# A change to a kernel

A Trainium2 kernel in raw Bass. Each change is traced through the code before it is run; then its result is given, and at the end why.

## The inputs

From the reference program:

~~~python
D_MODEL = 2048
BATCH = 1
SEQ = 256
DEPTH = 1
DEC_BATCH = 1
DEC_SEQ = 256
PAST_LEN = 128
HEAD_DIM = 128
EPS = 1e-6
QBLOCK = 128
GRID_W = 64
A_GROUPS = ((128, 1), (512, 4), (2048, 16))
A_HEADS_PER_GROUP = 4
A_HEADS = A_HEADS_PER_GROUP * len(A_GROUPS)
A_WIDTH = A_HEADS * HEAD_DIM
A_OUT = A_HEADS_PER_GROUP * HEAD_DIM
ROPE_THETA_A = 500000.0
ROT_A = HEAD_DIM // 4
B_Q_HEADS = 8
B_KV_HEADS = 2
B_Q_WIDTH = B_Q_HEADS * HEAD_DIM
B_KV_WIDTH = B_KV_HEADS * HEAD_DIM
ROPE_THETA_B = 10000.0
AXIAL_HALF = HEAD_DIM // 2
IN_SPLITS = (A_WIDTH, A_WIDTH, A_WIDTH, B_Q_WIDTH, B_KV_WIDTH, B_KV_WIDTH, D_MODEL, D_MODEL)
IN_WIDTH = sum(IN_SPLITS)
PEER_HEADS = 8
PEER_NKEYS = 128
PEER_EXPERTS = PEER_NKEYS * PEER_NKEYS
PEER_QDIM = 256
PEER_TOPK = 16
PEER_CHUNK = 128
kernel_name = "hybrid_dilated_axial_peer_encoder"
_drawn_inputs = setup_inputs
def setup_inputs(seed: int = 0) -> dict:
    key = jax.random.key(seed)
    ks = jax.random.split(key, 16)
    f32 = jnp.float32
    def nrm(k, shape, scale):
        return jax.random.normal(k, shape, f32) * scale
    def gain(k, shape):
        return 1.0 + 0.02 * jax.random.normal(k, shape, f32)
    return {
        "x_prompt": jax.random.normal(ks[0], (BATCH, SEQ, D_MODEL), f32),
        "x_sample": jax.random.normal(ks[1], (DEC_BATCH, DEC_SEQ, D_MODEL), f32),
        "g_mix": gain(ks[2], (DEPTH, D_MODEL)),
        "w_in": nrm(ks[3], (DEPTH, D_MODEL, IN_WIDTH), D_MODEL ** -0.5),
        "qn_a": gain(ks[4], (DEPTH, HEAD_DIM)),
        "kn_a": gain(ks[5], (DEPTH, HEAD_DIM)),
        "qn_b": gain(ks[6], (DEPTH, HEAD_DIM)),
        "kn_b": gain(ks[7], (DEPTH, HEAD_DIM)),
        "w_br_a": nrm(ks[8], (DEPTH, A_OUT, D_MODEL), A_OUT ** -0.5),
        "w_br_b": nrm(ks[9], (DEPTH, B_Q_WIDTH, D_MODEL), B_Q_WIDTH ** -0.5),
        "w_out": nrm(ks[10], (DEPTH, D_MODEL, D_MODEL), D_MODEL ** -0.5),
        "g_ffn": gain(ks[11], (DEPTH, D_MODEL)),
        "w_pq": nrm(ks[12], (DEPTH, D_MODEL, PEER_HEADS * PEER_QDIM), D_MODEL ** -0.5),
        "sub_keys": nrm(ks[13], (DEPTH, PEER_HEADS, 2, PEER_NKEYS, PEER_QDIM // 2), (PEER_QDIM // 2) ** -0.5),
        "u_emb": nrm(ks[14], (DEPTH, PEER_EXPERTS, D_MODEL), D_MODEL ** -0.5),
        "v_emb": nrm(ks[15], (DEPTH, PEER_EXPERTS, D_MODEL), PEER_HEADS ** -0.5),
    }
def setup_inputs(seed=0):
    import zlib
    import numpy as np
    out = dict(_drawn_inputs(seed))
    spreads = {}
    factors = {'g_mix': 5.079, 'qn_a': 7.549, 'kn_a': 6.558, 'qn_b': 8.0, 'kn_b': 8.0, 'g_ffn': 8.0}
    for name, (base, spread) in spreads.items():
        noise = np.random.default_rng([zlib.crc32(name.encode()), seed]).standard_normal(out[name].shape)
        drawn = base * np.exp(spread * noise) if base else spread * noise
        out[name] = __import__('jax').numpy.asarray(drawn.astype(out[name].dtype))
    for name, factor in factors.items():
        out[name] = (out[name] * factor).astype(out[name].dtype)
    return out
~~~

## The kernel

This version passes the check below. Parts that the changes do not touch are left out, as marked.

~~~python
import numpy as np
import concourse.bass as bass
from concourse import mybir
F32 = mybir.dt.float32
F32R = mybir.dt.float32r
BF16 = mybir.dt.bfloat16
U32 = mybir.dt.uint32
ALU = mybir.AluOpType
ACT = mybir.ActivationFunctionType
AX = mybir.AxisListType
P = 128
D = 2048
KC = D // P
TOK = 256
NT = TOK // P
REQ = 2
# ... lines 17 to 20 left out
CT = 512
SK = 2
SPC = KC // SK
RING = 4
# ... lines 25 to 28 left out
GATE_CT = 8
ROT = 16
PH, NKEYS, TOPK = 8, 128, 16
SEL = PH * TOPK
GROUPS = NT * SEL // 8
# ... lines 34 to 39 stand in the diff
N_QK = 9
QK_PAIRS = 5
QK_OPS = 14
SQUARES = 4 * (QK_PAIRS - 1) + NT
N_UNITS = 16
# ... lines 45 to 47 left out
class Counter:
    def __init__(self, sem):
        self.sem, self.n, self.base = sem, 0, 0
    def after(self, eng, ins):
        self.n += 1
        ins.then_inc(self.sem, 1)
        eng.wait_ge(self.sem, self.base + self.n)
def encoder(nc, x, g_mix_b, g_ffn_b, w_in, gains, w_br_a, w_br_b, w_out, w_pq, sub_keys, u_emb, v_emb,
# ... lines 56 to 58 left out
    def at(name, offset, shape, dtype):
        place[name] = nc.alloc_sbuf_tensor_at(name, [P] + shape, dtype, offset=offset)
        return place[name]
    o = base
    ident = at("ident", o, [P], F32); o += 512
# ... lines 64 to 67 left out
    sel_t = at("sel_t", o, [3, TOK], F32)
# ... lines 69 to 79 left out
    R_HT = o; o += 32768
    R_RAW = o; o += 49152
    R_OT = o; o += 24576
    R_W = o; o += 16384
    R_SPLIT = o; o += 19968
    R_H2 = o; o += 16384
    R_ROWS = o; o += 32768
    ht_hi = at("ht_hi", R_HT, [KC, TOK], F32R)
    ht_lo = at("ht_lo", R_HT + 16384, [KC, TOK], F32R)
# ... lines 89 to 106 left out
    w_hi = at("w_hi", R_SPLIT, [2, SK, CT], F32R)
    w_lo = at("w_lo", R_SPLIT + 8192, [2, SK, CT], F32R)
    h2 = [at("h2_0", R_H2, [NT, D], F32), at("h2_1", R_OT, [NT, D], F32)]
    prob = at("prob", R_SPLIT, [2, A_GROUPS * TOK], F32)
    pt = at("pt", R_SPLIT + 6144, [2, 6, TOK], F32)
    rt = at("rt", R_OT, [4, 256], F32)
    sq = at("sq", R_OT + 4096, [4 * 4, DH], F32)
    ss = at("ss", R_OT + 12288, [16], F32)
    root = at("root", R_OT + 12352, [16], F32)
    rs = at("rs", R_OT + 12416, [16], F32)
# ... lines 117 to 123 stand in the diff
    topf = at("topf", R_RAW + 34816, [2 * PH, TOPK], F32)
    cv = at("cv", R_RAW + 35840, [PH, TOPK], F32)
    ci = at("ci", R_RAW + 36352, [PH, TOPK], U32)
    cpart = at("cpart", R_RAW + 36864, [SEL], U32)
    cpf = at("cpf", R_RAW + 37376, [SEL], F32)
    keys = at("keys", R_RAW + 37888, [2, NT, SEL], F32)
# ... lines 130 to 133 left out
    coefs = at("coefs", R_RAW, [HB, TOK], F32)
    c_hi = at("c_hi", R_RAW + 65536, [2, TOK], F32R)
    c_lo = at("c_lo", R_RAW + 67584, [2, TOK], F32R)
    ge = at("ge", R_RAW + 69632, [2, TOK], F32)
# ... lines 138 to 141 left out
    ps = nc.alloc_psum_tensor("ps", [P, 8, 512], F32)
    S = nc.alloc_semaphore
    consts_in = S("consts_in")
    x_in, g_in, xres_in, g2_in, sk_in, y_out, x1_back = (S(n) for n in ("x_in", "g_in", "xres_in", "g2_in", "sk_in", "y_out", "x1_back"))
    w_loaded = [S(f"w_loaded{j}") for j in range(RING)]
    hi_ready, lo_ready, slab_done = S("hi_ready"), S("lo_ready"), S("slab_done")
    acc_free = S("acc_free")
    done = {n: S(f"done_{n}") for n in ("pe", "act", "dve")}
    dve_own, dve_qk_own = S("dve_own"), S("dve_qk_own")
# ... lines 151 to 157 stand in the diff
    sum_ready, mean_ready, root_ready = S("sum_ready"), S("mean_ready"), S("root_ready")
    normed, turned, turn_hi, turn_lo = S("normed"), S("turned"), S("turn_hi"), S("turn_lo")
    eps_ready, squared, rooted, roped, qk_turned, qk_out = (
        S(n) for n in ("eps_ready", "squared", "rooted", "roped", "qk_turned", "qk_out"))
    sc_ready, sc_max, exp_done, p_ready, p_turned, pt_ready, pv_ready, o_hi, o_lo = (
        S(n) for n in ("sc_ready", "sc_max", "exp_done", "p_ready", "p_turned", "pt_ready", "pv_ready", "o_hi", "o_lo"))
    merged, merged_hi = S("merged"), S("merged_hi")
    sk_turned, sk_out, s_ready, s_out, shifted, exped = (S(n) for n in ("sk_turned", "sk_out", "s_ready", "s_out", "shifted", "exped"))
# ... lines 166 to 178 left out
    table_g0 = [[g + 4 * HB * h, g + 4 * HB * h + 2 * HB] for h in range(HALVES)]
# ... lines 180 to 187 left out
    def enter(eng, me, n):
        for other in done:
            if other != me and n:
                eng.wait_ge(done[other], n)
    def leave(eng, me):
        eng.drain().then_inc(done[me], 1)
    block_cm = nc.Block()
    with block_cm as block:
        @block.sync
        def _(sp):
            def load(src, slot, g_):
                if not isinstance(g_, int) or g_ >= RING:
                    sp.wait_ge(lo_ready, g_ - RING + 1)
                sp.dma_start(w[:, slot, :, :], src).then_inc(w_loaded[slot], 16)
            def stream(name, ph):
                view, col0 = w_view[name]
                def pair(i, tiles=None):
                    for c in range(2):
                        for j in range(SPC):
                            g_ = i * (2 * SPC) + (ph["g0"] + SPC * c + j)
# ... lines 208 to 231 left out
            for h in range(HALVES):
                for table, emb in enumerate((u_emb, v_emb)):
                    blocks = emb.rearrange("(b p) d -> p b d", p=P)
# ... lines 235 to 241 left out
        def _(pool):
            pool.wait_ge(consts_in, 96)
            pool.wait_ge(staged, 1)
            def gather(K, j, table):
                pool.wait_ge(used, K * 8 + (8 * GROUPS * table + j + 2))
                pool.tensor_tensor(tick[:, j // 2:j // 2 + 1], iota[:, 0:1], iota[:, 0:1], ALU.add).then_inc(ticked, 1)
                for jj in (j, j + 1):
                    pool.indirect_dma_start(rows[:, jj % ROWS, :], None, (u_emb, v_emb)[table],
                                            bass.IndirectOffsetOnAxis(ap=stage_i[:, jj:jj + 1], axis=0)).then_inc(row_in[jj % ROWS], 16)
# ... lines 251 to 255 left out
        def _(act):
            for dst, src in ((ident[:, :], ident_c), (rope_a[:, :, :, :], rope_a_c), (rope_b[:, :, :, :, :], rope_b_c),
                             (gain[:, :, :], gains), (mask[:, :, :], mask_c), (iota[:, :], iota_c)):
                act.dma_start(dst, src).then_inc(consts_in, 16)
            def split_hi(g_, j):
                act.wait_ge(w_loaded[j % RING], loads(g_, j))
                act.wait_ge(slab_done, g_ + 1)
                act.activation(w_hi[:, j % 2, :, :], w[:, j % RING, :, :], ACT.Copy).then_inc(hi_ready, 1)
            def loads(g_, j):
                return (g_ - (j % RING)) * (16 // RING) + 16
            def stream(ph, evacuate, beside=lambda i, j: None):
# ... lines 267 to 274 left out
                def out(ct, side):
                    act.wait_ge(slab_done, ct * SPC + (ph["g0"] + SPC + 2))
# ... lines 277 to 288 left out
            def normalise(k):
# ... lines 290 to 295 left out
                act.activation(stat[:, 4:6], stat[:, 2:4], ACT.Sqrt).then_inc(root_ready, 1)
                for t in range(NT):
                    for q in range(4):
                        m = k * 8 + t * 4 + q
# ... lines 300 to 305 stand in the diff
                xr = x[r].rearrange("(t p) d -> p t d", p=P)
                yr = y[r].rearrange("(t p) d -> p t d", p=P)
                enter(act, "act", n)
                act.dma_start(xin[:, :, :], xr).then_inc(x_in, 16)
# ... lines 310 to 339 left out
                for u in range(N_QK):
                    act.wait_ge(qk_turned, 9 * r + u + 1)
                    b0 = 4 * (u % 2)
                    if u < 8:
                        act.activation(raw[:, u, :, :], ps[:, b0:b0 + 2, :], ACT.Copy).then_inc(qk_out, 1)
                    else:
                        act.activation(raw[:, u, :, 0:TOK], ps[:, b0, :].rearrange("p (h t) -> p h t", h=2),
                                       ACT.Copy).then_inc(qk_out, 1)
                def exponentials(u):
# ... lines 349 to 352 left out
                    else:
                        b0 = 2 * (u % 2)
# ... lines 355 to 390 left out
                for ct in range(4):
# ... lines 392 to 395 left out
                    act.activation(ht_hi[:, 4 * ct:4 * ct + 4, :], m1[:, :, :], ACT.Copy).then_inc(merged_hi, 1)
# ... lines 397 to 408 left out
                for i in range(2 * ph["pq"]["pairs"] * SPC):
                    split_hi(ph["pq"]["g0"] + i, i % RING)
                    if i % SPC == 3 and i > SPC:
# ... lines 412 to 414 left out
                        act.wait_ge(slab_done, ph["pq"]["g0"] + SPC * (ct + 1) + 2)
                        act.activation(qt[:, 4 * ct:4 * ct + 4, :].rearrange("p a t -> p (a t)"),
                                       ps[:, 2 * (ct % 2):2 * (ct % 2) + 2, :].rearrange("p b c -> p (b c)"),
                                       ACT.Copy).then_inc(acc_free, 1)
                act.wait_ge(slab_done, ph["pq"]["g0"] + SPC * 4 + 2)
                act.activation(qt[:, 12:16, :].rearrange("p a t -> p (a t)"),
                               ps[:, 2:4, :].rearrange("p b c -> p (b c)"), ACT.Copy).then_inc(acc_free, 1)
                for q in range(4):
                    act.wait_ge(sk_turned, 4 * r + q + 1)
                    act.activation(skt[:, 4 * q:4 * q + 4, :].rearrange("p a n -> p (a n)"), ps[:, 4 + q, :],
                                   ACT.Copy).then_inc(sk_out, 1)
                leave(act, "act"); n += 1
                enter(act, "act", n)
                for q in range(8):
                    act.wait_ge(s_ready, 8 * r + q + 1)
                    t, c = q // 4, q % 4
# ... lines 431 to 442 stand in the diff
                enter(act, "act", n)
                if h == 0:
                    act.wait_ge(dots_done, 1)
                    act.activation(coef[:, :, :], dots[:, :, :], ACT.Gelu).then_inc(gelu_done, 1)
# ... lines 447 to 475 stand in the diff
                with act.Fori(0, HB // BODY) as i:
                    for j in range(2 * BODY):
                        split_hi(i * (2 * BODY) + (g0 + j), j)
                        if j % 2 == 0:
                            act.activation(c_hi[:, j // 2 % 2, :],
                                           coefs[:, bass.ds(i * BODY + j // 2, 1), :].rearrange("p a t -> p (a t)"),
                                           ACT.Copy).then_inc(c_hi_ready, 1)
# ... lines 483 to 490 left out
            act.wait_ge(y_out, 16 * (REQ + 1))
            act.wait_ge(y_half, 16 * HALVES)
        @block.vector
        def _(dve):
            own, qk_own = Counter(dve_own), Counter(dve_qk_own)
# ... lines 496 to 500 left out
            def split_lo(g_, j):
                dve.wait_ge(hi_ready, g_ + 1)
                dve.tensor_tensor(w_lo[:, j % 2, :, :], w[:, j % RING, :, :], w_hi[:, j % 2, :, :].bitcast(F32),
                                  ALU.subtract).then_inc(lo_ready, 1)
            def turn(K, j, table, t):
                first = table
                n_ = K * 8 + (8 * GROUPS * first + j)
                if j == 0:
                    dve.wait_ge(copied, K + (GROUPS * first + 1))
                    if table:
                        dve.wait_ge(used, n_ + ROWS)
                        dve.tensor_copy(stage_d[:, :], coef[:, :, :].rearrange("p t k -> p (t k)")[:, bass.ds(K * 8, 8)]).then_inc(copied, 1)
                        dve.wait_ge(copied, K + (GROUPS * first + 2))
                row = rows[:, j % ROWS, :]
                dve.wait_ge(row_in[j % ROWS], K * (16 * 8 // ROWS) + (16 * 8 // ROWS * GROUPS * first + 16 * (j // ROWS + 1)))
                if table == 0:
                    dve.tensor_tensor_reduce(out=row, in0=row, in1=h2[0][:, t, :], scale=1.0, scalar=0.0, op0=ALU.mult,
                                             op1=ALU.add, accum_out=stage_d[:, j:j + 1]).then_inc(used, 1)
                else:
                    dve.wait_ge(used, n_ + ROWS)
                    dve.scalar_tensor_tensor(acc[:, t, :], row, stage_d[:, j:j + 1], acc[:, t, :],
                                             ALU.mult, ALU.add).then_inc(used, 1)
                if j in (3, 7):
                    h = j // 4
                    dve.wait_ge(ticked, K * 4 + (4 * GROUPS * first + 2 * h + 2))
                    dve.tensor_copy(stage_i[:, 4 * h:4 * h + 4],
                                    eidx[:, bass.ds(K * 8 + (8 * GROUPS * table + 8 + 4 * h), 4)])
# ... lines 528 to 533 stand in the diff
                    for _ in range(m):
                        turn(taken[0] // 8, taken[0] % 8, 0, taken[0] // SEL)
                        taken[0] += 1
            def stream(ph, r):
                k0 = taken[0] // 8
# ... lines 539 to 551 left out
            def normalise(k, src, dst):
                dve.wait_ge(sum_ready, NT * (k + 1))
                dve.tensor_scalar(stat[:, 2:4], stat[:, 0:2], 1.0 / D, EPS, ALU.mult, ALU.add).then_inc(mean_ready, 1)
# ... lines 555 to 557 left out
                for t in range(NT):
                    dve.scalar_tensor_tensor(dst[:, t, :], src[:, t, :], stat[:, 6 + t:7 + t], gvec[:, :],
                                             ALU.mult, ALU.mult).then_inc(normed, 1)
                for t in range(NT):
                    for q in range(4):
                        dve.wait_ge(turn_hi, k * 8 + t * 4 + q + 1)
                        dve.tensor_tensor(ht_lo[:, 4 * q:4 * q + 4, t * P:(t + 1) * P],
                                          ps[:, 4 + q, :].rearrange("p (k t) -> p k t", k=4),
                                          ht_hi[:, 4 * q:4 * q + 4, t * P:(t + 1) * P].bitcast(F32),
                                          ALU.subtract).then_inc(turn_lo, 1)
            n = 0
            dve.wait_ge(consts_in, 96)
            for r in range(REQ):
# ... lines 571 to 576 left out
                k0 = taken[0] // 8
# ... lines 578 to 584 left out
                def norm_step(i, j, tiles, rotation):
# ... lines 586 to 592 left out
                    if 0 <= c < tiles:
                        for h in range(heads):
                            v = tile_of(i, c)[:, t, h * DH:(h + 1) * DH]
                            k = (c * NT + t) * heads + h
                            ins = dve.scalar_tensor_tensor(v, v, rs[:, k:k + 1], gain[:, rotation(c)[0], :], ALU.mult, ALU.mult)
# ... lines 598 to 611 left out
                def rotate_a(v, heads):
                    v = v.rearrange("p t (h d) -> p t h d", d=DH)
                    cs = [rope_a[:, k, :, :].unsqueeze(2).to_broadcast([P, NT, heads, ROT]) for k in range(2)]
                    rotate(v[:, :, :, 0:ROT], v[:, :, :, ROT:2 * ROT], cs[0], cs[1],
                           lambda k: rt[:, k, 0:NT * heads * ROT].rearrange("p (t h d) -> p t h d", h=heads, d=ROT))
                def rotate_b(v, heads):
                    for t in range(NT):
                        vt = v[:, t, 0:heads * DH].rearrange("p (h s d) -> p h s d", s=2, d=64)
                        cs = [rope_b[:, k, t, :, :].unsqueeze(1).to_broadcast([P, heads, 2, 32]) for k in range(2)]
# ... lines 621 to 624 left out
                with dve.Fori(1, A_GROUPS + 1) as i:
                    per = QK_OPS
# ... lines 627 to 636 left out
                def maxima(u):
                    dve.wait_ge(sc_ready, N_UNITS * r + u + 1)
                    b0 = 2 * (u % 2)
# ... lines 640 to 679 left out
                for ct in range(4):
# ... lines 681 to 684 left out
                    for side in range(2):
                        dve.wait_ge(slab_done, ph["branch"]["g0"] + BR_SLABS * ct + (BR_A, BR_SLABS)[side] + 2)
                        if ct and side == 0:
                            dve.wait_ge(merged_hi, 4 * r + ct)
                        dve.tensor_tensor((m1, m2)[side][:, :, :].rearrange("p a t -> p (a t)"),
                                          ps[:, 2 * side:2 * side + 2, :].rearrange("p b c -> p (b c)"),
                                          sg[:, KC * side + 4 * ct:KC * side + 4 * ct + 4, :].rearrange("p a t -> p (a t)"),
                                          ALU.mult).then_inc(acc_free, 1)
# ... lines 693 to 700 left out
                def residual(ct):
                    dve.wait_ge(slab_done, ph["out"]["g0"] + SPC * (ct + 1) + 2)
# ... lines 703 to 714 left out
                stream(ph["pq"], r)
                leave(dve, "dve"); n += 1
                enter(dve, "dve", n)
                if r == 0:
                    own.after(dve, dve.memset(eidx[:, 2 * NT * SEL:], 0))
# ... lines 720 to 742 stand in the diff
                    own.after(dve, dve.tensor_tensor(
# ... lines 744 to 756 stand in the diff
                            own.after(dve, dve.tensor_scalar(cpart[:, :], cflat, 15, None, ALU.bitwise_and))
# ... lines 758 to 772 stand in the diff
                    own.after(dve, dve.reciprocal(gsum[:, :], gsum[:, :]))
                    own.after(dve, dve.tensor_tensor(gv, gv, gsum[:, :].unsqueeze(2).to_broadcast([P, PH, TOPK]), ALU.mult))
                if r == 1:
                    dve.drain().then_inc(sel_ready, 1)
                else:
# ... lines 778 to 780 left out
            dve.wait_ge(copied, GROUPS + 1)
            dve.drain().then_inc(dots_done, 1)
            for h in range(HALVES):
                enter(dve, "dve", n)
                if h == 0:
                    dve.wait_ge(gelu_done, 1)
# ... lines 787 to 793 stand in the diff
                        dve.tensor_tensor(match1[:, c, :, :], iota[:, HB * h:HB * h + HB].unsqueeze(1).to_broadcast([P, SPAN, HB]),
                                          sel_t[:, 0, span].unsqueeze(2).to_broadcast([P, SPAN, HB]),
                                          ALU.is_equal).then_inc(matched, 1)
                        dve.tensor_tensor(pick2[:, c, :, :], iota[:, :].unsqueeze(1).to_broadcast([P, SPAN, NKEYS]),
                                          sel_t[:, 1, span].unsqueeze(2).to_broadcast([P, SPAN, NKEYS]), ALU.is_equal)
                        dve.wait_ge(matched, i * 8 + (TOK // SPAN * h + j + 1))
# ... lines 800 to 840 stand in the diff
                for t in range(NT):
                    for c in range(4):
                        ins = dve.tensor_tensor(total[:, t, c * CT:(c + 1) * CT], ps[:, 4 * t + c, :], total[:, t, c * CT:(c + 1) * CT], ALU.add)
                ins.then_inc(total_done, 1)
                leave(dve, "dve"); n += 1
            dve.drain().then_inc(acc_done, 1)
        @block.tensor
        def _(pe):
# ... lines 849 to 855 stand in the diff
                for part, (wt, other) in enumerate(((w_hi, hi), (w_hi, lo), (w_lo, hi))):
                    if part == 0:
                        pe.wait_ge(hi_ready, g_ + 1)
                    if part == 2:
                        pe.wait_ge(lo_ready, g_ + 1)
                    for kk in range(SK):
                        k = ks + kk
                        start = first and part == 0 and kk == 0
                        stop = last and part == 2 and kk == SK - 1
                        if form == "rows":
                            for t in range(NT):
                                ins = pe.matmul(ps[:, b0 + t, :], other[:, k, t * P:(t + 1) * P], wt[:, j % 2, kk, :],
                                                start=start, stop=stop)
                        else:
                            for q in range(4):
                                ins = pe.matmul(ps[:, b0 + q // 2, (q % 2) * TOK:(q % 2 + 1) * TOK],
                                                wt[:, j % 2, kk, q * P:(q + 1) * P], other[:, k, :],
                                                start=start and q % 2 == 0, stop=stop, skip_group_check=True)
                ins.then_inc(slab_done, 1)
                return ins
# ... lines 876 to 884 left out
            def normalise(k, src):
                for t in range(NT):
                    pe.wait_ge(normed, k * NT + t + 1)
                    for q in range(4):
                        if t:
                            pe.wait_ge(turn_lo, k * 8 + q + 1)
# ... lines 891 to 896 stand in the diff
                enter(pe, "pe", n)
                normalise(2 * r, x1)
                leave(pe, "pe"); n += 1
                enter(pe, "pe", n)
# ... lines 901 to 904 left out
                for u in range(N_QK):
# ... lines 906 to 908 left out
                    b0 = 4 * (u % 2)
# ... lines 910 to 915 left out
                def scores(u):
                    uu = N_UNITS * r + u
                    b0 = 2 * (u % 2)
# ... lines 919 to 988 left out
                enter(pe, "pe", n)
                for q in range(8):
                    t, c = q // 4, q % 4
                    for k in range(4):
                        ins = pe.matmul(ps[:, q, k * P:(k + 1) * P], qt[:, 4 * c + k, t * P:(t + 1) * P], skt[:, 4 * c + k, :],
# ... lines 994 to 1005 stand in the diff
            for h in range(HALVES):
                enter(pe, "pe", n)
# ... lines 1008 to 1014 stand in the diff
                                                start=(k == 0), stop=(k == 1))
# ... lines 1016 to 1050 stand in the diff
                for k in range(8):
                    pe.matmul(ps[:, k, :], zeros[:, 0:P], zeros[:, :], start=True, stop=True)
                with pe.Fori(0, HB // BODY) as i:
                    for j in range(2 * BODY):
                        c, b = j % 2, j // 2
                        for part, (cf, wt) in enumerate(((c_hi, w_hi), (c_lo, w_hi), (c_hi, w_lo))):
                            if part == 0:
                                pe.wait_ge(hi_ready, i * (2 * BODY) + (g0 + j + 1))
                                pe.wait_ge(c_hi_ready, i * BODY + (HB * h + b + 1))
                            if part == 1:
                                pe.wait_ge(c_lo_ready, i * BODY + (HB * h + b + 1))
                            if part == 2:
                                pe.wait_ge(lo_ready, i * (2 * BODY) + (g0 + j + 1))
# ... lines 1064 to 1067 left out
                        ins.then_inc(slab_done, 1)
                leave(pe, "pe"); n += 1
                enter(pe, "pe", n); leave(pe, "pe"); n += 1
def kernel(**inputs):
# ... lines 1072 to 1079 left out
    def table(pos, dim, theta):
        inv = np.float32(theta) ** (-(np.arange(0, dim, 2, dtype=np.float32) / np.float32(dim)))
        ang = pos.astype(np.float32)[:, None] * inv[None, :].astype(np.float32)
        return np.stack([np.cos(ang), np.sin(ang)]).astype(np.float32)
# ... lines 1084 to 1101 left out
~~~

## The check

Each version is built for the chip and then run in the instruction-level simulator with its race detector on. The run must end, and the outputs must be finite and agree with the reference within bounds. A version can fail by a data race, a semaphore race, a deadlock, NaN or inf, wrong values, a read of memory that it has not written, or a refusal by the build. The simulator fills memory that was never written with NaN and refuses most reads of bytes that still belong to an earlier tile.

## Change 1, to the kernel above

~~~diff
--- before.py
+++ after.py
@@ -34,6 +34,8 @@
 HALVES, HB = 2, NKEYS // 2
 BODY = 8
 SPAN = 8
+EARLY = HB // 2
+G_TURNS, U_TURNS, V_TURNS = TOK // SPAN, (48, 80), 48
 NEG = -1.0e30
 LOWEST = -3.0e38
 TILE_ORDER = (0, 3, 1, 4, 2, 5, 9, 10, 11, 6, 7, 8)
@@ -117,7 +119,7 @@
     rtmp = at("rtmp", R_OT + 12480, [16], F32)
     ust = at("ust", R_SPLIT + 19296, [N_UNITS, 8], F32)
     s = at("s", R_OT, [NT, 2 * PH, NKEYS], F32)
-    cand = at("cand", R_SPLIT, [PH, TOPK * TOPK], F32)
+    cand = at("cand", R_RAW + 40960, [PH, TOPK * TOPK], F32)
     eq = at("eq", R_OT + 16384, [PH * TOPK, TOPK], F32)
     topv = at("topv", R_RAW + 32768, [2 * PH, TOPK], F32)
     topi = at("topi", R_RAW + 33792, [2 * PH, TOPK], U32)
@@ -151,7 +153,7 @@
     used, copied, staged = S("used"), S("copied"), S("staged")
     ticked, acc_done, x1_in1 = S("ticked"), S("acc_done"), S("x1_in1")
     zero_ready, sel_ready, sel_turned, sel_out = S("zero_ready"), S("sel_ready"), S("sel_turned"), S("sel_out")
-    picks_free = S("picks_free")
+    picks_free, weighed = S("picks_free"), S("weighed")
     matched, picks_ready, spread = S("matched"), S("picks_ready"), S("spread")
     u_turned, a_free, c_made, c_hi_ready, c_lo_ready, total_done, y_half = (
         S(n) for n in ("u_turned", "a_free", "c_made", "c_hi_ready", "c_lo_ready", "total_done", "y_half"))
@@ -300,6 +302,27 @@
                         act.wait_ge(turned, m + 1)
                         act.activation(ht_hi[:, 4 * q:4 * q + 4, t * P:(t + 1) * P],
                                        ps[:, 4 + q, :].rearrange("p (k t) -> p k t", k=4), ACT.Copy).then_inc(turn_hi, 1)
+            def u_blocks(h, b0, count, late):
+                g0 = table_g0[h][0] + 2 * b0
+                def activate(b, par):
+                    act.wait_ge(slab_done, b * 2 + (g0 + 2 + 2))
+                    if late:
+                        act.wait_ge(c_made, b + (HB * h + b0 - EARLY + 1))
+                        out = ge[:, par, :]
+                    else:
+                        out = coefs[:, bass.ds(b + b0, 1), :].rearrange("p a t -> p (a t)")
+                    act.activation(out, ps[:, 4 + par, 0:TOK], ACT.Gelu).then_inc(a_free, 1)
+                def blocks(i, first=False):
+                    for j in range(2 * BODY):
+                        act.wait_ge(u_turned, i * (2 * BODY) + (2 * (HB * h + b0) + j + 1))
+                        act.wait_ge(slab_done, i * (2 * BODY) + (g0 + j + 1))
+                        act.activation(w_hi[:, j % 2, :, :], ps[:, 2 * (j % 2):2 * (j % 2) + 2, :], ACT.Copy).then_inc(hi_ready, 1)
+                        if j % 2 == 0 and not (first and j == 0):
+                            activate(i * BODY + (j // 2 - 1), (j // 2 - 1) % 2)
+                blocks(0, True)
+                with act.Fori(1, count // BODY) as i:
+                    blocks(i)
+                activate(count - 1, 1)
             n = 0
             for r in range(REQ):
                 ph = phases[r]
@@ -431,12 +454,15 @@
                     act.activation(s[:, t, 4 * c:4 * c + 4, :].rearrange("p a n -> p (a n)"), ps[:, q, :],
                                    ACT.Copy).then_inc(s_out, 1)
                 for t in range(NT):
+                    if r == 1:
+                        early = EARLY // NT
+                        u_blocks(0, early * t, early, 0)
                     act.wait_ge(shifted, NT * r + t + 1)
                     act.activation(gsel[r][:, t, :], gsel[r][:, t, :], ACT.Exp).then_inc(exped, 1)
                 if r == 1:
                     act.wait_ge(sel_turned, 1)
-                    act.activation(sel_t[:, 0:2, :].rearrange("p a t -> p (a t)"), ps[:, 0, :], ACT.Copy)
-                    act.activation(sel_t[:, 2, :], ps[:, 1, 0:TOK], ACT.Copy)
+                    act.activation(sel_t[:, 0:2, :].rearrange("p a t -> p (a t)"), ps[:, 6, :], ACT.Copy)
+                    act.activation(sel_t[:, 2, :], ps[:, 7, 0:TOK], ACT.Copy)
                 leave(act, "act"); n += 1
             yr = [y[r].rearrange("(t p) d -> p t d", p=P) for r in range(REQ)]
             for h in range(HALVES):
@@ -447,29 +473,16 @@
                     act.dma_start(acc[:, :, :], yr[0]).then_inc(x1_back, 16)
                 else:
                     act.wait_ge(y_half, 16)
-                with act.Fori(0, TOK // 16) as i:
+                k0 = 0 if h else EARLY
+                with act.Fori(0, TOK // (2 * SPAN)) as i:
                     for c in range(2):
-                        act.wait_ge(picks_free, i * 2 + (TOK // 8 * h + c + 3))
-                        act.activation(coefs[:, :, bass.ds(i * 16 + 8 * c, 8)],
-                                       ps[:, c, :].rearrange("p (m k) -> p k m", m=8), ACT.Copy).then_inc(spread, 1)
+                        act.wait_ge(picks_free, i * 2 + (TOK // SPAN * h + c + 3))
+                        act.activation(coefs[:, k0:, bass.ds(i * (2 * SPAN) + SPAN * c, SPAN)],
+                                       ps[:, c, :].rearrange("p (m k) -> p k m", m=SPAN)[:, k0:, :], ACT.Copy).then_inc(spread, 1)
                 leave(act, "act"); n += 1
                 enter(act, "act", n)
-                g0 = table_g0[h][0]
-                def activate(b, par):
-                    act.wait_ge(slab_done, b * 2 + (g0 + 2 + 2))
-                    act.wait_ge(c_made, b + (HB * h + 1))
-                    act.activation(ge[:, par, :], ps[:, 4 + par, 0:TOK], ACT.Gelu).then_inc(a_free, 1)
-                def blocks(i, first=False):
-                    for j in range(2 * BODY):
-                        act.wait_ge(u_turned, i * (2 * BODY) + (2 * HB * h + j + 1))
-                        act.wait_ge(slab_done, i * (2 * BODY) + (g0 + j + 1))
-                        act.activation(w_hi[:, j % 2, :, :], ps[:, 2 * (j % 2):2 * (j % 2) + 2, :], ACT.Copy).then_inc(hi_ready, 1)
-                        if j % 2 == 0 and not (first and j == 0):
-                            activate(i * BODY + (j // 2 - 1), (j // 2 - 1) % 2)
-                blocks(0, True)
-                with act.Fori(1, HB // BODY) as i:
-                    blocks(i)
-                activate(HB - 1, 1)
+                b0 = 0 if h else EARLY
+                u_blocks(h, b0, HB - b0, 1)
                 leave(act, "act"); n += 1
                 enter(act, "act", n)
                 g0 = table_g0[h][1]
@@ -528,6 +541,18 @@
                 if j == 7 and table == 0:
                     dve.wait_ge(used, n_ + ROWS + 1)
                     dve.tensor_copy(dots[:, :, :].rearrange("p t k -> p (t k)")[:, bass.ds(K * 8, 8)], stage_d[:, :]).then_inc(copied, 1)
+            def split_turned(g_, j):
+                dve.wait_ge(hi_ready, g_ + 1)
+                dve.tensor_tensor(w_lo[:, j % 2, :, :], ps[:, 2 * (j % 2):2 * (j % 2) + 2, :],
+                                  w_hi[:, j % 2, :, :].bitcast(F32), ALU.subtract).then_inc(lo_ready, 1)
+            early_slabs = [0]
+            def beside(r, m=1):
+                for _ in range(m if r == 1 else 0):
+                    j = early_slabs[0]
+                    split_turned(table_g0[0][0] + j, j)
+                    if j % 4 != 3:
+                        turns(1, 1)
+                    early_slabs[0] += 1
             taken = [0]
             def turns(r, m):
                 if r == 1:
@@ -720,23 +745,17 @@
                 for t in range(NT):
                     dve.wait_ge(s_out, 8 * r + 4 * t + 4)
                     def top16(values, val, idx, m):
-                        for k in range(m):
-                            ins = dve.max(val(k)[:, 0:8], values(k))
-                        own.after(dve, ins)
-                        turns(r, 3)
-                        for k in range(m):
-                            dve.max_index(idx(k)[:, 0:8], val(k)[:, 0:8], values(k))
-                        turns(r, 3)
-                        for k in range(m):
-                            ins = dve.match_replace(values(k), val(k)[:, 0:8], values(k), LOWEST)
-                        own.after(dve, ins)
-                        for k in range(m):
-                            ins = dve.max(val(k)[:, 8:16], values(k))
-                        own.after(dve, ins)
-                        for k in range(m):
-                            ins = dve.max_index(idx(k)[:, 8:16], val(k)[:, 8:16], values(k))
-                        own.after(dve, ins)
-                        turns(r, 3)
+                        def each(step):
+                            for k in range(m):
+                                ins = step(k)
+                                if k % (m // 2) == m // 2 - 1:
+                                    beside(r)
+                            own.after(dve, ins)
+                        each(lambda k: dve.max(val(k)[:, 0:8], values(k)))
+                        each(lambda k: dve.max_index(idx(k)[:, 0:8], val(k)[:, 0:8], values(k)))
+                        each(lambda k: dve.match_replace(values(k), val(k)[:, 0:8], values(k), LOWEST))
+                        each(lambda k: dve.max(val(k)[:, 8:16], values(k)))
+                        each(lambda k: dve.max_index(idx(k)[:, 8:16], val(k)[:, 8:16], values(k)))
                     top16(lambda k: s[:, t, k, :], lambda k: topv[:, k, :], lambda k: topi[:, k, :], 2 * PH)
                     own.after(dve, dve.tensor_copy(topf[:, :, :], topi[:, :, :]))
                     pairs_v = topv[:, :, :].rearrange("p (h c) k -> p h c k", c=2)
@@ -744,13 +763,14 @@
                         cand[:, :, :].rearrange("p h (a b) -> p h a b", a=TOPK),
                         pairs_v[:, :, 0, :].unsqueeze(3).to_broadcast([P, PH, TOPK, TOPK]),
                         pairs_v[:, :, 1, :].unsqueeze(2).to_broadcast([P, PH, TOPK, TOPK]), ALU.add))
+                    beside(r, 2)
                     top16(lambda k: cand[:, k, :], lambda k: cv[:, k, :], lambda k: ci[:, k, :], PH)
                     dve.tensor_tensor(gsel[r][:, t, :].rearrange("p (h k) -> p h k", h=PH), cv[:, :, :],
                                       cv[:, :, 0:1].to_broadcast([P, PH, TOPK]), ALU.subtract).then_inc(shifted, 1)
                     cflat = ci[:, :, :].rearrange("p h k -> p (h k)")
                     pairs_i = topf[:, :, :].rearrange("p (h c) k -> p h c k", c=2)
+                    beside(r)
                     for c in range(2):
-                        turns(r, 3)
                         if c == 0:
                             own.after(dve, dve.tensor_scalar(cpart[:, :], cflat, 4, None, ALU.logical_shift_right))
                         else:
@@ -758,15 +778,19 @@
                         own.after(dve, dve.tensor_copy(cpf[:, :], cpart[:, :]))
                         own.after(dve, dve.tensor_tensor(eq[:, :, :], cpf[:, :].unsqueeze(2).to_broadcast([P, SEL, TOPK]),
                                                          iota[:, 0:TOPK].unsqueeze(1).to_broadcast([P, SEL, TOPK]), ALU.is_equal))
+                        beside(r, 1)
                         eqh = eq[:, :, :].rearrange("p (h k) a -> p h k a", h=PH)
                         own.after(dve, dve.tensor_tensor(eqh, eqh, pairs_i[:, :, c, :].unsqueeze(2).to_broadcast([P, PH, TOPK, TOPK]),
                                                          ALU.mult))
+                        beside(r, 2)
                         own.after(dve, dve.tensor_reduce(keys[:, c, t, :], eq[:, :, :], AX.X, ALU.add))
+                        beside(r)
                     if r == 0:
                         own.after(dve, dve.scalar_tensor_tensor(esum[:, :], keys[:, 0, t, :], float(NKEYS), keys[:, 1, t, :], ALU.mult, ALU.add))
                         for table in range(2):
                             k = (NT * table + t) * SEL
                             own.after(dve, dve.tensor_copy(eidx[:, k:k + SEL], esum[:, :]))
+                    beside(r, (EARLY * 2 // NT) * (t + 1) - early_slabs[0])
                     dve.wait_ge(exped, NT * r + t + 1)
                     gv = gsel[r][:, t, :].rearrange("p (h k) -> p h k", h=PH)
                     own.after(dve, dve.tensor_reduce(gsum[:, :], gv, AX.X, ALU.add))
@@ -787,7 +811,8 @@
                     own.after(dve, dve.tensor_tensor(coef[:, :, :], coef[:, :, :], gsel[0][:, :, :], ALU.mult))
                     own.after(dve, dve.tensor_copy(weight_split[:, 0, :], sel_t[:, 2, :]))
                     own.after(dve, dve.tensor_tensor(weight_split[:, 1, :], sel_t[:, 2, :], weight_split[:, 0, :].bitcast(F32), ALU.subtract))
-                with dve.Fori(0, TOK // (8 * SPAN)) as i:
+                    dve.wait_ge(x1_back, 16)
+                def spans(i, first=False):
                     for j in range(8):
                         c, span = j % 2, bass.ds(i * (8 * SPAN) + SPAN * j, SPAN)
                         dve.wait_ge(picks_free, i * 8 + (TOK // SPAN * h + j + 1))
@@ -800,41 +825,56 @@
                         dve.tensor_tensor(pick1[:, c, :, :, :], match1[:, c, :, :].unsqueeze(1).to_broadcast([P, 2, SPAN, HB]),
                                           weight_split[:, :, span].bitcast(F32).unsqueeze(3).to_broadcast([P, 2, SPAN, HB]),
                                           ALU.mult).then_inc(picks_ready, 1)
+                        if h == 0:
+                            if not (first and j == 0):
+                                weigh_early(i * 8 + (j - 1), 1 - c)
+                            turn(i, j, 1, 0)
+                def weigh_early(span, c):
+                    dve.wait_ge(picks_free, span + 3)
+                    cs = coefs[:, 0:EARLY, bass.ds(span * SPAN, SPAN)]
+                    dve.tensor_tensor(cs, cs, ps[:, c, :].rearrange("p (m k) -> p k m", m=SPAN)[:, 0:EARLY, :], ALU.mult).then_inc(weighed, 1)
+                if h == 0:
+                    spans(0, True)
+                    with dve.Fori(1, TOK // (8 * SPAN)) as i:
+                        spans(i)
+                    weigh_early(TOK // SPAN - 1, 1)
+                else:
+                    with dve.Fori(0, TOK // (8 * SPAN)) as i:
+                        spans(i)
+                leave(dve, "dve"); n += 1
+                def table(K0, rounds, count, n_turns, slab):
+                    per, per_turns = 2 * count // rounds, n_turns // rounds
+                    with dve.Fori(0, rounds) as i:
+                        k = 0
+                        for j in range(per):
+                            slab(i, per // 2, j)
+                            while k < (j + 1) * per_turns // per:
+                                turn(i * (per_turns // 8) + (K0 + k // 8), k % 8, 1, h)
+                                k += 1
+                enter(dve, "dve", n)
+                b0 = 0 if h else EARLY
+                K1 = GROUPS // HALVES * h + (0 if h else G_TURNS // 8)
+                def weigh(b, par):
+                    dve.wait_ge(a_free, b + (HB * h + b0 + 3))
+                    cb = coefs[:, bass.ds(b + b0, 1), :].rearrange("p a t -> p (a t)")
+                    dve.tensor_tensor(cb, cb, ge[:, par, :], ALU.mult).then_inc(c_made, 1)
+                def u_slab(i, blocks, j):
+                    split_turned(i * (2 * blocks) + (table_g0[h][0] + 2 * b0 + j), j)
+                    if j % 2 and j > 1:
+                        weigh(i * blocks + (j // 2 - 1), (j // 2 - 1) % 2)
+                    if j == 2 * blocks - 1:
+                        weigh(i * blocks + j // 2, j // 2 % 2)
+                table(K1, 2, HB - b0, U_TURNS[h], u_slab)
                 leave(dve, "dve"); n += 1
                 enter(dve, "dve", n)
-                g0 = table_g0[h][0]
-                if h == 0:
-                    dve.wait_ge(x1_back, 16)
-                def weigh(b, par):
-                    dve.wait_ge(a_free, b + (HB * h + 3))
-                    cb = coefs[:, bass.ds(b, 1), :].rearrange("p a t -> p (a t)")
-                    dve.tensor_tensor(cb, cb, ge[:, par, :], ALU.mult).then_inc(c_made, 1)
-                def blocks(i, first=False):
-                    for j in range(2 * BODY):
-                        dve.wait_ge(hi_ready, i * (2 * BODY) + (g0 + j + 1))
-                        dve.tensor_tensor(w_lo[:, j % 2, :, :], ps[:, 2 * (j % 2):2 * (j % 2) + 2, :],
-                                          w_hi[:, j % 2, :, :].bitcast(F32), ALU.subtract).then_inc(lo_ready, 1)
-                        if j % 2:
-                            if not (first and j == 1):
-                                weigh(i * BODY + (j // 2 - 1), (j // 2 - 1) % 2)
-                            turn(i + 2 * BODY * h, j // 2, 1, h)
-                blocks(0, True)
-                with dve.Fori(1, HB // BODY) as i:
-                    blocks(i)
-                weigh(HB - 1, 1)
-                leave(dve, "dve"); n += 1
-                enter(dve, "dve", n)
-                g0 = table_g0[h][1]
-                with dve.Fori(0, HB // BODY) as i:
-                    for j in range(2 * BODY):
-                        split_lo(i * (2 * BODY) + (g0 + j), j)
-                        if j % 2 == 0:
-                            dve.wait_ge(c_hi_ready, i * BODY + (HB * h + j // 2 + 1))
-                            dve.tensor_tensor(c_lo[:, j // 2 % 2, :],
-                                              coefs[:, bass.ds(i * BODY + j // 2, 1), :].rearrange("p a t -> p (a t)"),
-                                              c_hi[:, j // 2 % 2, :].bitcast(F32), ALU.subtract).then_inc(c_lo_ready, 1)
-                        else:
-                            turn(i + (2 * BODY * h + BODY), j // 2, 1, h)
+                def v_slab(i, blocks, j):
+                    split_lo(i * (2 * blocks) + (table_g0[h][1] + j), j)
+                    if j % 2 == 0:
+                        dve.wait_ge(c_hi_ready, i * blocks + (HB * h + j // 2 + 1))
+                        dve.tensor_tensor(c_lo[:, j // 2 % 2, :],
+                                          coefs[:, bass.ds(i * blocks + j // 2, 1), :].rearrange("p a t -> p (a t)"),
+                                          c_hi[:, j // 2 % 2, :].bitcast(F32), ALU.subtract).then_inc(c_lo_ready, 1)
+                table(K1 + U_TURNS[h] // 8, 2, HB, V_TURNS, v_slab)
                 leave(dve, "dve"); n += 1
                 enter(dve, "dve", n)
                 dve.wait_ge(x1_in1, 16 * (h + 1))
@@ -849,7 +889,7 @@
             pe.wait_ge(consts_in, 96)
             pe.sem_inc(slab_done, 2)
             pe.sem_inc(acc_free, 2)
-            for sem in (picks_free, spread, a_free, c_made):
+            for sem in (picks_free, spread, weighed, a_free, c_made):
                 pe.sem_inc(sem, 2)
             def slab(g_, j, ks, form, lhs, b0, first, last):
                 hi, lo = lhs
@@ -891,6 +931,36 @@
                         for c in range(4):
                             ins = pe.transpose(ps[:, 4 + q, c * P:(c + 1) * P], src[:, t, (4 * q + c) * P:(4 * q + c + 1) * P], ident[:, :])
                         ins.then_inc(turned, 1)
+            def u_blocks(h, b0, count):
+                g0 = table_g0[h][0] + 2 * b0
+                def turn_block(G, j):
+                    pe.wait_ge(w_loaded[j % RING], (G + (g0 - j % RING)) * (16 // RING) + 16)
+                    pe.wait_ge(lo_ready, G + (g0 - 1))
+                    for k in range(8):
+                        ins = pe.transpose(ps[:, 2 * (j % 2) + k // 4, k % 4 * P:(k % 4 + 1) * P],
+                                           w[:, j % RING, k // 4, k % 4 * P:(k % 4 + 1) * P], ident[:, :])
+                    ins.then_inc(u_turned, 1)
+                def blocks(i, last=False):
+                    for j in range(2 * BODY):
+                        if not (last and j == 2 * BODY - 1):
+                            turn_block(i * (2 * BODY) + (j + 1), j + 1)
+                        c, b = j % 2, j // 2
+                        if c == 0:
+                            pe.wait_ge(a_free, i * BODY + (HB * h + b0 + b + 1))
+                        for part, (wt, other) in enumerate(((w_hi, ht_hi), (w_hi, ht_lo), (w_lo, ht_hi))):
+                            if part == 0:
+                                pe.wait_ge(hi_ready, i * (2 * BODY) + (g0 + j + 1))
+                            if part == 2:
+                                pe.wait_ge(lo_ready, i * (2 * BODY) + (g0 + j + 1))
+                            for k in range(8):
+                                ins = pe.matmul(ps[:, 4 + b % 2, 0:TOK], wt[:, j % 2, k // 4, k % 4 * P:(k % 4 + 1) * P],
+                                                other[:, 8 * c + k, :], start=(c == 0 and part == 0 and k == 0),
+                                                stop=(c == 1 and part == 2 and k == 7))
+                        ins.then_inc(slab_done, 1)
+                turn_block(0, 0)
+                with pe.Fori(0, count // BODY - 1) as i:
+                    blocks(i)
+                blocks(count // BODY - 1, True)
             n = 0
             for r in range(REQ):
                 ph = phases[r]
@@ -994,12 +1064,14 @@
                                         start=True, stop=True)
                     ins.then_inc(s_ready, 1)
                 if r == 1:
+                    pe.wait_ge(s_out, 8 * REQ)
+                    u_blocks(0, 0, EARLY)
                     pe.wait_ge(sel_ready, 1)
                     for k in range(3):
                         for t in range(NT):
                             src = keys[:, k, t, :] if k < 2 else gsel[1][:, t, :]
                             c0 = k % 2 * TOK + t * P
-                            ins = pe.transpose(ps[:, k // 2, c0:c0 + P], src, ident[:, :])
+                            ins = pe.transpose(ps[:, 6 + k // 2, c0:c0 + P], src, ident[:, :])
                     ins.then_inc(sel_turned, 1)
                 leave(pe, "pe"); n += 1
             pe.wait_ge(zero_ready, 1)
@@ -1008,7 +1080,9 @@
                 with pe.Fori(0, TOK // 16) as i:
                     for c in range(2):
                         pe.wait_ge(picks_ready, i * 2 + (TOK // SPAN * h + c + 1))
-                        pe.wait_ge(spread, i * 2 + (TOK // 8 * h + c + 1))
+                        pe.wait_ge(spread, i * 2 + (TOK // SPAN * h + c + 1))
+                        if h == 0:
+                            pe.wait_ge(weighed, i * 2 + (c + 1))
                         for m in range(8):
                             for k in range(2):
                                 ins = pe.matmul(ps[:, c, m * HB:(m + 1) * HB], pick2[:, c, m, :], pick1[:, c, k, m, :],
@@ -1016,35 +1090,8 @@
                         ins.then_inc(picks_free, 1)
                 leave(pe, "pe"); n += 1
                 enter(pe, "pe", n)
-                g0 = table_g0[h][0]
-                def turn_block(G, j):
-                    pe.wait_ge(w_loaded[j % RING], (G + (g0 - j % RING)) * (16 // RING) + 16)
-                    pe.wait_ge(lo_ready, G + (g0 - 1))
-                    for k in range(8):
-                        ins = pe.transpose(ps[:, 2 * (j % 2) + k // 4, k % 4 * P:(k % 4 + 1) * P],
-                                           w[:, j % RING, k // 4, k % 4 * P:(k % 4 + 1) * P], ident[:, :])
-                    ins.then_inc(u_turned, 1)
-                def blocks(i, last=False):
-                    for j in range(2 * BODY):
-                        if not (last and j == 2 * BODY - 1):
-                            turn_block(i * (2 * BODY) + (j + 1), j + 1)
-                        c, b = j % 2, j // 2
-                        if c == 0:
-                            pe.wait_ge(a_free, i * BODY + (HB * h + b + 1))
-                        for part, (wt, other) in enumerate(((w_hi, ht_hi), (w_hi, ht_lo), (w_lo, ht_hi))):
-                            if part == 0:
-                                pe.wait_ge(hi_ready, i * (2 * BODY) + (g0 + j + 1))
-                            if part == 2:
-                                pe.wait_ge(lo_ready, i * (2 * BODY) + (g0 + j + 1))
-                            for k in range(8):
-                                ins = pe.matmul(ps[:, 4 + b % 2, 0:TOK], wt[:, j % 2, k // 4, k % 4 * P:(k % 4 + 1) * P],
-                                                other[:, 8 * c + k, :], start=(c == 0 and part == 0 and k == 0),
-                                                stop=(c == 1 and part == 2 and k == 7))
-                        ins.then_inc(slab_done, 1)
-                turn_block(0, 0)
-                with pe.Fori(0, HB // BODY - 1) as i:
-                    blocks(i)
-                blocks(HB // BODY - 1, True)
+                b0 = 0 if h else EARLY
+                u_blocks(h, b0, HB - b0)
                 leave(pe, "pe"); n += 1
                 enter(pe, "pe", n)
                 g0 = table_g0[h][1]
~~~

### Trace

1. Hunks in order.
- Adds `EARLY` = 32, `G_TURNS` = 32, `U_TURNS`, `V_TURNS`.
- `cand` moves from `R_SPLIT` to `R_RAW + 40960`, 8192 bytes.
- New semaphore `weighed`.
- ScalarE `u_blocks`: `w_hi`, banks 0-5, `coefs` or `ge`; called early twice for `r == 1`; `sel_t` reads banks 6, 7.
- ScalarE spread copies only `coefs[:, k0:]`; the late `u_blocks` starts at `b0`.
- VectorE `split_turned` and `beside`; `top16` rebuilt around `each`.
- `x1_back` wait moved; `spans`, `weigh_early`, `table`, `u_slab`, `v_slab` added.
- TensorE: `weighed` starts at 2; `u_blocks(0, 0, EARLY)` runs after `s_out`; selection transposes use banks 6, 7; the spread waits on `weighed`.

2. Space: does early `coefs` or `cand` hit live bytes? Blocks 0-31 cover `R_RAW` 0..32767, and `topv` starts at 32768. `keys` ends at 37888 + 2048 = 39936. `cand` covers 40960..49151, ending at `R_OT`. Lines 130-133 are left out, so other tenants there cannot be listed. `w_hi` and `w_lo` are now free of `cand`. The placement of `qt` and `skt` is left out; ScalarE's first Gelu waits on `slab_done`, which follows `pe.wait_ge(s_out, 8 * REQ)` and so all score matmuls.

3. Count of `beside` calls per `t`: `top16` has 5 `each` with 2 calls (k = 7, 15 for m = 16; k = 3, 7 for m = 8), so 10 each. The sum is 10 + 2 + 10 + 1 + 2 × (1 + 2 + 1) = 31. The closing call adds 32 × (t + 1) minus the count = 1. That gives 32 slabs per `t`, matching ScalarE's 16 blocks × 2.

4. Turn counts. Old table-0 turns for `r == 1`, per `t`: 9 + 9 + 6 = 24. New: 32 slabs less the 8 with `j % 4 == 3` = 24. Table 1 with `GROUPS` = 32: h = 0 has K 0-3 in `spans`, `K1` = 4, 48 turns to K 9, then K 10-15. h = 1 has `K1` = 16, 80 turns to K 25, then K 26-31. `per_turns` is 24, 40, 24, all multiples of 8. Every turn is taken once, in order.

5. Early slabs, with g0 = `table_g0[0][0]`. TensorE `turn_block(0, 0)` needs `lo_ready >= g0 - 1`, already met. ScalarE j = 0 waits `u_turned >= 1` and `slab_done >= g0 + 1`; the count stands at g0 + 2. VectorE slab 0 waits `hi_ready >= g0 + 1`. That wait also puts its read of banks 0-1 after ScalarE's read. Writing `w_lo` slot j % 2 follows ScalarE's `slab_done` wait for slab j - 2. Second call, b0 = 16: `u_turned >= 33`, `slab_done >= g0 + 33`, which is slab 30 done. The closing `activate(15, 1)` waits g0 + 34, slab 31. TensorE block b waits `a_free >= b + 1`, the Gelu of block b - 2 on the same bank. The counts line up.

6. Is there a cycle? TensorE turns slab 32 before the matmuls of slab 31, needing `lo_ready >= g0 + 31`, slab 30, which VectorE gives in t = 0. VectorE gives slab 31 before `dve.wait_ge(exped, ...)`. ScalarE finishes `activate(15, 1)`, waits on `shifted` (incremented earlier) and runs Exp. The sync engine's `load` waits only on `lo_ready` in the printed lines; lines 208-231 and 235-241 are left out. No cycle appears in what is printed.

7. Banks 6, 7: the transposes follow `s_out >= 16` and `sel_ready`; ScalarE reads after `sel_turned`. `sel_ready` comes from a drain after slab 63. Ordered.

8. Spread, h = 0. VectorE span n waits `picks_free >= n + 1`. `weigh_early(n - 1, 1 - c)` waits `picks_free >= n + 2`, TensorE's span n - 1 done. TensorE span n waits `weighed >= n + 1` and `spread >= n + 1`, both readers of span n - 2. So the bank is not rewritten under a reader. The last call `weigh_early(31, 1)` waits 34 = 2 + 32. In SBUF, ScalarE writes `coefs[:, 32:]` and VectorE `coefs[:, 0:32]`, disjoint, both written before use.

9. The two readers of one span. ScalarE waits `picks_free >= i * 2 + c + 3` and reads `ps[:, c, :]...[:, k0:, :]`. VectorE waits `span + 3` and reads `ps[:, c, :]...[:, 0:EARLY, :]`. For span 0 both wait for 3 and read bank 0 on all 128 partitions; span 31 has both at 34 on bank 1. Does a line order them? `weigh_early` does not wait on `spread`, and ScalarE does not wait on `weighed`. The Trainium skill, "PSUM — Partial Sum Buffer", states that two engines in one bank and quadrant at once collide, ScalarE read against VectorE read included, even on disjoint columns. The old code had ScalarE as the only reader here. This is an unordered same-bank pair on all 32 spans.

10. `each` and its neighbours on VectorE. `own.after` attaches the increment to the last step and waits for it, so the next `each` starts after that step completes. `turn` inside `beside` touches `rows`, `stage_d`, `stage_i`, `eidx`, `h2[0]` and `dots`, none shared with `s`, `cand` or `eq`. The added waits after the first `max_index` only tighten the order.

11. Late u phase, h = 0, b0 = 32. `c_made` stands at 2. ScalarE b = 0 waits 0 + 32 - 32 + 1 = 1; b = 2 waits 3, the weigh of block 0 on the same `ge` slot. VectorE waits `a_free >= b + 35`: 2 + 32 early + b + 1. For h = 1, `c_made` stands at 34, b = 2 waits 64 - 32 + 3 = 35; `a_free` stands at 66 and the wait is b + 67. In `u_slab` with 16 blocks, j = 3 weighs block 0, and j = 31 weighs 14 then 15. TensorE needs `hi_ready` and `lo_ready` of slab 31 and `a_free`, none of which waits for these last two weighs, so round ends do not block.

12. Moved `x1_back` wait: it now stands before `spans`, ahead of the first table-1 `turn` reading `acc`. ScalarE issues that load before its spread loop. `coef` is finished through `own.after` before the first `stage_d` copy. Operands are legal: `weigh_early` has one PSUM input and an SBUF output.

13. Weighing. Counts, slots and waits in steps 2-8 and 10-12 close, and no deadlock comes earlier on the printed lines. The one open fault is step 9: ScalarE and VectorE released by the same `picks_free` value onto the same PSUM bank with nothing between them, on every span of h = 0. The remaining doubt is whether the detector treats two reads of disjoint columns as a conflict. The forecast is a data race by PSUM bank conflict at span 0 of the first half.

Verdict before the run: it fails with a data race (chance of passing: 30 in 100).

### Result

The version failed with a data race.

~~~text
PsumBankConflict: PSUM bank conflict (core 0): Activation READ(ps) and the earlier DVE READ(ps) both use PSUM bank 0, partitions 0-31, and nothing orders them: the earlier instruction is DVE instruction #2362 and engine Activation is only synchronized with DVE instructions through #2356.
Prior Instruction I-9224 : DVE TensorTensor wait:S[picks_free]>=3 out=[dt.float32@coefs_111_set:[[16384, 128], [256, 32], [1, 8]]] in=[dt.float32@coefs_111_set:[[16384, 128], [256, 32], [1, 8]], dt.float32@ps_set:[[4096, 128], [1, 32], [64, 8]]] op=AluOpType.mult  update:S[weighed]++1
Current Instruction I-4647 : ACT Activation out=[dt.float32@coefs_111_set:R[Activation_tmp_4645][[16384, 128], [256, 32], [1, 8]]] in=[dt.float32@ps_set+32:[[4096, 128], [1, 32], [64, 8]], 0, 1, 0] func=ActivationFunctionType.Copy  update:S[spread]++1
~~~

## Trying a fix

Step 9 found it: VectorE's `weigh_early` multiply (I-9224, #2362) and ScalarE's copy (I-4647, synchronized through #2356) both read PSUM bank 0 after `picks_free` reaches 3. A repair can order each pair; `weigh_early` can wait for that span's `spread` increment.

~~~diff
--- before.py
+++ after.py
@@ -832,4 +832,5 @@
                 def weigh_early(span, c):
                     dve.wait_ge(picks_free, span + 3)
+                    dve.wait_ge(spread, span + 3)
                     cs = coefs[:, 0:EARLY, bass.ds(span * SPAN, SPAN)]
                     dve.tensor_tensor(cs, cs, ps[:, c, :].rearrange("p (m k) -> p k m", m=SPAN)[:, 0:EARLY, :], ALU.mult).then_inc(weighed, 1)
~~~

`spread` starts at 2 and ScalarE's copy of span n brings it to n + 3, so VectorE reads after that copy. ScalarE's next read of the bank follows TensorE's `weighed` wait. ScalarE's copy waits only on `picks_free`, so no cycle arises. Later phases, not reached before, and left-out placements are the remaining risk; the printed counts close, so a pass is likely. Chance of passing: 85 in 100.

The patched version passed the check.

The patched version passed the simulator's check; it was not run on a chip. The run confirms that ordering the two reads closes the conflict and that the later phases pass. The patch cures the fault: it gives up only the overlap of two reads of one bank. The kept `picks_free` wait is already implied by the `spread` wait. ScalarE could instead wait on `weighed` in half `h == 0`.

## Why change 1 failed

The deciding rule is in the Trainium skill, "PSUM — Partial Sum Buffer": two engines in one bank and quadrant at once collide, read against read and on disjoint columns included. Before the change ScalarE was the only reader of these banks in this phase. A chip would be harmed where the two reads overlap: the same page reports status 1004 and wrong data for colliding readers (not run on a chip).

The trace in hindsight. Step 9 decided it and holds. The result settles the doubt in step 13: the detector does report two reads of disjoint columns in one bank. The trace named no second fault, and the pass of the patched version agrees with the counts in steps 3-8 and 11. Steps 2 and 6 said that they rested on left-out lines. Step 5's "the count stands at g0 + 2" also depends on `g`, the base from which the printed `table_g0` line counts, and the lines that set `g` are not printed.

To carry over. When a change splits the evacuation of one PSUM bank between ScalarE and VectorE, check that, wherever both read the same bank and quadrant, one read starts only after the other has completed, for example by a wait on its completion semaphore or by a chain of waits that leads back to it. A shared wait on the producer's semaphore, and disjoint columns, do not separate two readers of the same bank and quadrant.
